# A change to a kernel

A Trainium2 kernel in Tile for eight cores. Each change is traced through the code before it is run; then its result is given, and at the end why.

## The inputs

From the reference program:

~~~python
D_MODEL = 1024
BATCH = 1
SEQ = 512
DEPTH = 1
D_PLE = 256
N_ATTN_HEADS = 8
HEAD_DIM = 64
D_ATTN = N_ATTN_HEADS * HEAD_DIM
N_GMLP_GROUPS = 8
GMLP_GROUP_DIM = 64
D_GMLP = N_GMLP_GROUPS * GMLP_GROUP_DIM
D_MIX = D_ATTN + D_GMLP
D_IN_PROJ = 3 * D_ATTN + 2 * D_GMLP
D_FF = 4 * D_MODEL
MOBA_BLOCK = 256
MOBA_TOPK = 3
Q_CHUNK = 128
GMLP_CHUNK = 128
ROPE_THETA = 500000.0
ROPE_DIM = HEAD_DIM // 4
NORM_EPS = 1e-6
NEG_INF = -1e30
kernel_name = "hymba_moba_gmlp_hybrid_layer"
_drawn_inputs = setup_float32
def setup_float32(seed: int = 0) -> dict:
    key = jax.random.key(0)
    ks = jax.random.split(key, 20)
    f32 = jnp.float32
    def nrm(k, shape, scale):
        return jax.random.normal(k, shape, f32) * scale
    def gain(k, shape):
        return 1.0 + 0.05 * jax.random.normal(k, shape, f32)
    return {
        "x": jax.random.normal(ks[0], (BATCH, SEQ, D_MODEL), f32),
        "p": jax.random.normal(ks[1], (DEPTH, BATCH, SEQ, D_PLE), f32),
        "mix_pre_g": gain(ks[2], (DEPTH, D_MODEL)),
        "w_in": nrm(ks[3], (DEPTH, D_MODEL, D_IN_PROJ), D_MODEL ** -0.5),
        "gmlp_ln_g": gain(ks[4], (DEPTH, D_GMLP)),
        "gmlp_ln_b": nrm(ks[5], (DEPTH, D_GMLP), 0.02),
        "w_s": nrm(ks[6], (DEPTH, N_GMLP_GROUPS, GMLP_CHUNK, GMLP_CHUNK), GMLP_CHUNK ** -0.5),
        "b_s": 1.0 + 0.1 * jax.random.normal(ks[7], (DEPTH, N_GMLP_GROUPS, GMLP_CHUNK), f32),
        "attn_out_g": gain(ks[8], (DEPTH, D_ATTN)),
        "gmlp_out_g": gain(ks[9], (DEPTH, D_GMLP)),
        "w_o": nrm(ks[10], (DEPTH, D_MIX, D_MODEL), D_MIX ** -0.5),
        "mix_post_g": gain(ks[11], (DEPTH, D_MODEL)),
        "mlp_pre_g": gain(ks[12], (DEPTH, D_MODEL)),
        "w_up": nrm(ks[13], (DEPTH, D_MODEL, D_FF), D_MODEL ** -0.5),
        "w_down": nrm(ks[14], (DEPTH, D_FF, D_MODEL), D_FF ** -0.5),
        "mlp_post_g": gain(ks[15], (DEPTH, D_MODEL)),
        "w_ple": nrm(ks[16], (DEPTH, D_PLE, D_MODEL), D_PLE ** -0.5),
        "w_ple_gate": nrm(ks[17], (DEPTH, D_MODEL, D_MODEL), D_MODEL ** -0.5),
        "b_ple_gate": nrm(ks[18], (DEPTH, D_MODEL), 0.02),
        "ple_post_g": gain(ks[19], (DEPTH, D_MODEL)),
    }
def setup_float32(seed=0):
    import zlib
    import numpy as np
    out = dict(_drawn_inputs(seed))
    spreads = {}
    factors = {}
    for name, (base, spread) in spreads.items():
        noise = np.random.default_rng([zlib.crc32(name.encode()), seed]).standard_normal(out[name].shape)
        drawn = base * np.exp(spread * noise) if base else spread * noise
        out[name] = __import__('jax').numpy.asarray(drawn.astype(out[name].dtype))
    for name, factor in factors.items():
        out[name] = (out[name] * factor).astype(out[name].dtype)
    return out
def setup_inputs():
    return {k: jnp.asarray(v).astype(jnp.bfloat16) for k, v in setup_float32(0).items()}
~~~

## The kernel

This version passes the check below.

~~~python
import numpy as np
import ml_dtypes
from concourse import mybir
import concourse.bass as bass
F32 = mybir.dt.float32
BF = mybir.dt.bfloat16
AF = mybir.ActivationFunctionType
ALU = mybir.AluOpType
AX = mybir.AxisListType
W8 = ("core_a", "core_b", "hbm")
G8 = [list(range(8))]
EPS = 1e-6
NEG = -1e30
def input_shard_spec():
    return {
        "gmlp_ln_g": (None, W8),
        "gmlp_ln_b": (None, W8),
        "w_s": (None, W8, None, None),
        "b_s": (None, W8, None),
        "w_up": (None, None, W8),
        "w_down": (None, W8, None),
    }
def _tables():
    pos = np.arange(512, dtype=np.float32)
    half = 8
    inv = np.float32(500000.0) ** (-np.arange(half, dtype=np.float32) / np.float32(half))
    ang = pos[:, None] * inv[None, :].astype(np.float32)
    cos, sin = np.cos(ang), np.sin(ang)
    c16 = np.concatenate([cos, cos], 1).reshape(4, 128, 16).transpose(1, 0, 2)
    s16 = np.concatenate([-sin, sin], 1).reshape(4, 128, 16).transpose(1, 0, 2)
    i = np.arange(128)
    quad = (i[:, None] % 32 == i[None, :] % 32).astype(np.float32)
    f32 = np.concatenate([c16.reshape(128, 64), s16.reshape(128, 64), quad], 1).astype(np.float32)
    ident = np.eye(128, dtype=np.float32)
    cmask = np.where(i[None, :] <= i[:, None], 0.0, NEG).astype(np.float32)
    tril_t = (i[:, None] <= i[None, :]).astype(np.float32)
    sel = np.zeros((128, 2, 32), np.float32)
    for r in range(8):
        for k in range(16):
            for m in range(2):
                sel[r * 16 + k, m, m * 16 + k] = 1
    ind = np.zeros((128, 2), np.float32)
    ind[:64, 0] = 1
    ind[64:, 1] = 1
    ones = np.zeros((128, 64), np.float32)
    ones[0] = 1
    qind = np.zeros((128, 128), np.float32)
    for q in range(4):
        qind[q, q * 32:(q + 1) * 32] = 1
    b16 = np.concatenate([cmask, tril_t, sel.reshape(128, 64), ones, ind, qind], 1).astype(ml_dtypes.bfloat16)
    return f32, b16, ident.astype(ml_dtypes.bfloat16)
def kernel(tc, ins, outs):
    nc = tc.nc
    out = outs[0]
    V, S, P, T, SP = nc.vector, nc.scalar, nc.gpsimd, nc.tensor, nc.sync
    f32np, b16np, idnp = _tables()
    f32d = nc.inline_tensor(f32np, name="tab_f32")
    b16d = nc.inline_tensor(b16np, name="tab_b16")
    idd = nc.inline_tensor(idnp, name="tab_id")
    E = mybir.EngineType
    with tc.sbuf_pool(name="sb", bufs=1) as sb, tc.psum_pool(name="ps", bufs=1) as psp:
        def st(shape, dt, name, bufs=1):
            return sb.tile(shape, dt, name=name, bufs=bufs)
        def pa(shape=(128, 512), dt=F32):
            return psp.tile(list(shape), dt, name="pa", tag="pa", bufs=4)
        def pt(shape, dt=BF):
            return psp.tile(list(shape), dt, name="pt", tag="pt", bufs=2)
        def pm(shape, dt=F32):
            return psp.tile(list(shape), dt, name="pm", tag="pm", bufs=1)
        def po(shape, dt=F32):
            return psp.tile(list(shape), dt, name="po", tag="po", bufs=1)
        xs = [st([128, 1024], BF, f"x{c}") for c in range(4)]
        win = st([128, 8, 5, 64], BF, "win")
        ident_t = st([128, 128], BF, "ident")
        cb = st([128, 514], BF, "cb")
        cf = st([128, 256], F32, "cf")
        gx = st([128, 8], BF, "gx")
        gst = st([24, 128], BF, "gst")
        ws = st([128, 128], BF, "ws")
        lng = st([128, 64], BF, "lng")
        lnb = st([128, 64], BF, "lnb")
        bsr = st([1, 128], BF, "bsr")
        G4 = st([4, 4, 256], BF, "G4")
        xr = st([64, 1024], BF, "xr")
        psb = st([64, 256], BF, "psb")
        wo = st([128, 8, 1024], BF, "wo")
        wup = st([128, 8, 512], BF, "wup")
        wdn = st([128, 4, 1024], BF, "wdn")
        wple = st([128, 2, 1024], BF, "wple")
        wgt = st([128, 8, 1024], BF, "wgt")
        def load_x(eng, c):
            eng.dma_start(out=xs[c][:], in_=ins["x"][0, c * 128:(c + 1) * 128, :])
        S.dma_start(out=ident_t[:], in_=idd[:])
        load_x(SP, 0)
        S.dma_start(out=gx[:], in_=ins["mix_pre_g"][0].rearrange("(p k) -> p k", k=8))
        load_x(S, 1)
        S.preload_act_table(AF.Gelu)
        pid_s = SP.partition_id()
        w5 = ins["w_in"][0].rearrange("(p kt) (b h d) -> p (kt b) h d", p=128, b=5, h=8)
        for a, b in ((0, 3), (3, 5), (5, 7), (7, 8)):
            SP.dma_start(out=win[:, a:b].rearrange("p k b d -> p (k b) d"),
                         in_=w5[:, a * 5:b * 5, bass.ds(pid_s, 1), :].rearrange("p b o d -> p b (o d)"))
        SP.dma_start(out=cf[:], in_=f32d[:])
        load_x(SP, 2)
        SP.dma_start(out=cb[:], in_=b16d[:])
        SP.dma_start(out=ws[:], in_=ins["w_s"][0, 0])
        load_x(SP, 3)
        P.dma_start(out=lnb[:], in_=ins["gmlp_ln_b"][0:1, :].broadcast_to([128, 64]))
        P.dma_start(out=bsr[:], in_=ins["b_s"][0, 0:1, :])
        P.dma_start(out=lng[:], in_=ins["gmlp_ln_g"][0:1, :].broadcast_to([128, 64]))
        def load_misc():
            P.dma_start(out=gst[8:16, 0:64], in_=ins["attn_out_g"][0].rearrange("(k p) -> k p", p=64))
            P.dma_start(out=gst[8:16, 64:128], in_=ins["gmlp_out_g"][0].rearrange("(k p) -> k p", p=64))
            P.dma_start(out=gst[16:24, :], in_=ins["mlp_post_g"][0].rearrange("(k p) -> k p", p=128))
            P.dma_start(out=gst[0:8, :], in_=ins["mlp_pre_g"][0].rearrange("(k p) -> k p", p=128))
            for j, nm_ in enumerate(("mix_post_g", "mlp_post_g", "ple_post_g", "b_ple_gate")):
                P.dma_start(out=G4[:, j, :], in_=ins[nm_][0].rearrange("(q f) -> q f", q=4))
        wov = ins["w_o"][0].rearrange("(b r d) n -> b d r n", b=2, d=64)
        def load_wo(b, r):
            SP.dma_start(out=wo[b * 64:(b + 1) * 64, r:r + 2, :], in_=wov[b, :, r:r + 2, :])
        def load_wo2(r):
            V.memset(wo[:, r:r + 2, 0:1], 0.0)
            load_wo(0, r)
            load_wo(1, r)
        def load_xr():
            V.memset(xr[:, 0:1], 0.0)
            for i in range(2):
                SP.dma_start(out=xr[i * 32:(i + 1) * 32, :], in_=ins["x"][0, bass.ds(pid_s * 32 + i * 256, 32), :])
        wupv = ins["w_up"][0].rearrange("(k p) n -> p k n", p=128)
        wdnv = ins["w_down"][0].rearrange("(k p) n -> p k n", p=128)
        wgtv = ins["w_ple_gate"][0].rearrange("(k p) n -> p k n", p=128)
        def load_wup(k):
            V.memset(wup[:, k:k + 2, 0:1], 0.0)
            SP.dma_start(out=wup[:, k:k + 2, :], in_=wupv[:, k:k + 2, :])
        def load_wdn(f):
            V.memset(wdn[:, f, 0:1], 0.0)
            SP.dma_start(out=wdn[:, f, :], in_=wdnv[:, f, :])
        def load_psb():
            for i in range(2):
                SP.dma_start(out=psb[i * 32:(i + 1) * 32, :], in_=ins["p"][0, 0, bass.ds(pid_s * 32 + i * 256, 32), :])
        def load_ple():
            V.memset(wple[:, :, 0:1], 0.0)
            for k in range(2):
                SP.dma_start(out=wple[:, k, :], in_=ins["w_ple"][0, k * 128:(k + 1) * 128, :])
        def load_wgt(k):
            V.memset(wgt[:, k, 0:1], 0.0)
            SP.dma_start(out=wgt[:, k, :], in_=wgtv[:, k, :])
        wz = st([128, 512], BF, "wz")
        V.memset(wz[:], 0.5)
        ident = ident_t[:]
        cmask = cb[:, 0:128]
        trilt = cb[:, 128:256]
        sel = cb[:, 256:320].rearrange("p (m c) -> p m c", m=2)
        ones1 = cb[0:1, 320:384]
        ind = cb[:, 384:386]
        qind = cb[0:4, 386:514]
        C16 = cf[:, 0:64].rearrange("p (c o d) -> p c o d", c=4, o=1)
        S16 = cf[:, 64:128].rearrange("p (c o d) -> p c o d", c=4, o=1)
        quad = cf[:, 128:256]
        nhalf = st([128, 4], F32, "nhalf")
        V.memset(nhalf[:], -0.5)
        H = range(2)
        st_src = [st([128, 2, 6], F32, f"st_src{i}") for i in H]
        st_all = [st([128, 8, 2, 6], F32, f"st_all{i}") for i in H]
        mixT = [st([128, 256], BF, f"mixT{i}") for i in H]
        mixA = [st([128, 8, 32], BF, f"mixA{i}") for i in H]
        hTm = [st([128, 8, 32], BF, f"hTm{i}") for i in H]
        hTa = [st([128, 8, 8, 32], BF, f"hTa{i}") for i in H]
        part = [st([128, 1024], BF, f"part{m}") for m in range(4)]
        pall = [st([128, 1024], BF, f"pall{m}") for m in range(4)]
        ob = [st([128, 256], BF, f"ob{i}") for i in H]
        oall = [st([128, 8, 256], BF, f"oall{i}") for i in H]
        opieces = {0: ((0, 128),), 1: tuple((q * 32, q * 32 + 32) for q in range(4))}
        so = [t[:] for t in st_all + mixA + hTa + pall] + [oall[i][a:b] for i in H for a, b in opieces[i]]
        with tc.collective(replica_groups=G8, shared_outs=so, sems=len(so)) as cc, \
                tc.manual_schedule(engines={E.PE, E.DVE, E.Activation}):
            sem_it = iter(cc.sems)
            def bcast(dst, src, **kw):
                sm = next(sem_it)
                inc = cc.remote_dma_broadcast_einops(dst, src, remote_sem=sm, **kw)
                return sm, inc
            def warm(n, wp=None):
                if wp is None:
                    wp = pa()[:]
                for _ in range(n):
                    T.matmul(wp, lhsT=wz[:, 0:wp.shape[0]], rhs=wz[:, 0:wp.shape[1]], start=True, stop=True)
            def v2(name, w=1, dt=F32):
                return [st([128, w], dt, f"{name}{i}") for i in H]
            ssx = v2("ssx", 2)
            ms = v2("ms", 2)
            rx = v2("rx", 2)
            A = [st([128, 2, 320], BF, f"A{i}") for i in H]
            qkT = [st([64, 2, 256], BF, f"qkT{i}") for i in H]
            uT = [st([128, 256], BF, f"uT{i}") for i in H]
            xT = [st([128, 8, 128], BF, f"xT{c}") for c in range(4)]
            gT = st([128, 24], F32, "gT")
            pj = {}
            tpx = {}
            def x_sq(c, eng):
                jk = st([128, 1024], BF, "jk", bufs=2)
                acc = ssx[c // 2][:, c % 2:c % 2 + 1]
                if eng is S:
                    S.activation(jk[:], xs[c][:], AF.Square, accum_out=acc)
                else:
                    eng.scalar_tensor_tensor(jk[:], xs[c][:], 1.0, xs[c][:], ALU.mult, ALU.mult, accum_out=acc)
            def x_tr(c):
                tpx[c] = pt([128, 8, 128]) if c < 2 else pa([128, 8, 128], BF)
                for k in range(8):
                    T.transpose(tpx[c][:, k, :], xs[c][:].rearrange("s (p k) -> s k p", k=8)[:, k, :], ident)
            def x_cp(c, a=0, b=8):
                if c >= 2:
                    V.tensor_copy(xT[c][:, a:b, :], tpx[c][:, a:b, :])
                    return
                V.tensor_tensor(xT[c][:, a:b, :], tpx[c][:, a:b, :],
                                gx[:, a:b].rearrange("p (k o) -> p k o", o=1).broadcast_to([128, b - a, 128]), ALU.mult)
            gxf = st([128, 8], F32, "gxf")
            win2 = st([128, 8, 320], BF, "win2")
            def fold(k):
                V.tensor_scalar(win2[:, k, :], win[:, k].rearrange("p b d -> p (b d)"), gxf[:, k:k + 1], None, ALU.mult)
            def x_r(i):
                V.tensor_scalar(ms[i][:], ssx[i][:], 1.0 / 1024, EPS, ALU.mult, ALU.add)
                P.tensor_tensor(rx[i][:], ms[i][:], nhalf[:, 0:2], ALU.pow)
            def x_r1(c):
                i, j = c // 2, slice(c % 2, c % 2 + 1)
                V.tensor_scalar(ms[i][:, j], ssx[i][:, j], 1.0 / 1024, EPS, ALU.mult, ALU.add)
                P.tensor_tensor(rx[i][:, j], ms[i][:, j], nhalf[:, 0:1], ALU.pow)
            def proj(ks, cs):
                for k in ks:
                    for c in cs:
                        T.matmul(pj[c][:], lhsT=xT[c][:, k, :], rhs=win[:, k].rearrange("p b d -> p (b d)") if c < 2 else win2[:, k, :],
                                 start=(k == 0), stop=(k == 7))
            def evac(c):
                if c >= 2:
                    S.activation(A[c // 2][:, c % 2, 0:192], pj[c][:, 0:192], AF.Copy, scale=rx[c // 2][:, c % 2:c % 2 + 1])
                    return
                V.tensor_scalar(A[c // 2][:, c % 2, 0:192], pj[c][:, 0:192], rx[c // 2][:, c % 2:c % 2 + 1], None, ALU.mult)
            def gelu(c):
                S.activation(A[c // 2][:, c % 2, 192:320], pj[c][:, 192:320], AF.Gelu, scale=rx[c // 2][:, c % 2:c % 2 + 1])
            rp = {}
            def rope(i):
                qk = A[i][:, :, 0:128].rearrange("p c (b d) -> p c b d", b=2)
                t1 = st([128, 2, 2, 16], F32, "t1", bufs=2)
                t2 = st([128, 2, 2, 16], F32, "t2", bufs=2)
                cs = slice(2 * i, 2 * i + 2)
                V.tensor_tensor(t1[:], qk[:, :, :, 0:16], C16[:, cs].broadcast_to([128, 2, 2, 16]), ALU.mult)
                V.tensor_tensor(t2[:, :, :, 0:8], qk[:, :, :, 8:16], S16[:, cs, :, 0:8].broadcast_to([128, 2, 2, 8]), ALU.mult)
                V.tensor_tensor(t2[:, :, :, 8:16], qk[:, :, :, 0:8], S16[:, cs, :, 8:16].broadcast_to([128, 2, 2, 8]), ALU.mult)
                rp[i] = (qk, t1, t2)
            def rope_b(i):
                qk, t1, t2 = rp[i]
                V.tensor_tensor(qk[:, :, :, 0:16], t1[:], t2[:], ALU.add)
            def stats(i):
                for j in H:
                    V.bn_stats(st_src[i][:, j, :], A[i][:, j, 256:320])
                sm, inc = bcast(st_all[i][:].rearrange("p r c s -> p r (c s)"), st_src[i][:].rearrange("p c s -> p (c s)"),
                                repeat="R p f -> S p R f")
                cc.wait_inc(sm, inc, acquire=[st_all[i][:]])
            qkp = {}
            def qk_tr(i):
                qps = pt([64, 2, 2, 128])
                for j in H:
                    for b in H:
                        T.transpose(qps[:, b, j, :], A[i][:, j, b * 64:(b + 1) * 64], ident)
                qkp[i] = qps
            def qk_cp(i):
                qps = qkp[i]
                V.tensor_scalar(qkT[i][:, 0, :], qps[:, 0].rearrange("p j d -> p (j d)"), 0.125, None, ALU.mult)
                V.tensor_copy(qkT[i][:, 1, :], qps[:, 1].rearrange("p j d -> p (j d)"))
            for i in H:
                V.memset(uT[i][0:64, :], 1.0)
            utp = {}
            def u_tr(i):
                ups = pt([128, 2, 128])
                for j in H:
                    T.transpose(ups[64:128, j, :], A[i][:, j, 192:256], ident)
                utp[i] = ups
            def u_cp(i):
                S.copy(uT[i][64:128, :], utp[i][64:128].rearrange("p j d -> p (j d)"))
            sps = {}
            def scores(c):
                sp = sps[c] = pa()
                qT = qkT[c // 2][:, 0, (c % 2) * 128:(c % 2 + 1) * 128]
                lo = 0
                if c >= 2:
                    T.matmul(sp[:, 0:256], lhsT=qT, rhs=qkT[0][:, 1, :], start=True, stop=False)
                    lo = 256
                n = (c + 1) * 128
                T.matmul(sp[:, lo:n], lhsT=qT, rhs=qkT[c // 2][:, 1, 0:n - lo], start=(c < 2), stop=False)
                T.matmul(sp[:, c * 128:n], lhsT=ident, rhs=cmask, start=False, stop=True)
            prs = [st([128, 512], BF, f"pr{c}") for c in range(4)]
            pTs = [st([128, 4, 128], BF, f"pT{c}") for c in range(4)]
            nms = [st([128, 1], F32, f"nms{c}") for c in range(4)]
            rss = [st([128, 1], F32, f"rss{c}") for c in range(4)]
            ris = [st([128, 1], F32, f"ris{c}") for c in range(4)]
            def mx(c):
                V.tensor_reduce(nms[c][:], sps[c][:, 0:(c + 1) * 128], AX.X, ALU.max, negate=True)
            def ex(c):
                n = (c + 1) * 128
                S.activation(prs[c][:, 0:n], sps[c][:, 0:n], AF.Exp, bias=nms[c][:, 0:1], accum_out=rss[c][:])
            def psc(c, eng):
                n = (c + 1) * 128
                V.reciprocal(ris[c][:], rss[c][:])
                eng.tensor_scalar(prs[c][:, 0:n], prs[c][:, 0:n], ris[c][:, 0:1], None, ALU.mult)
            def ptr(c, cp):
                pps = pt([128, 4, 128])
                for k in range(c + 1):
                    T.transpose(pps[:, k, :], prs[c][:, k * 128:(k + 1) * 128], ident)
                cp(pTs[c][:, 0:c + 1, :], pps[:, 0:c + 1, :])
            psM = {}
            wsT = st([128, 128], BF, "wsT")
            def ws_prep():
                wsT_ps = pt([128, 128])
                T.transpose(wsT_ps[:], ws[:], ident)
                V.tensor_tensor(wsT[:], wsT_ps[:], trilt, ALU.mult)
            def g_bias(i):
                psM[i] = po([128, 256])
                w2 = wsT[:].rearrange("p (o t) -> p o t", o=1).broadcast_to([128, 2, 128])
                b2 = bsr[:].rearrange("p (o t) -> p o t", o=1).broadcast_to([1, 2, 128])
                T.matmul(psM[i][64:128, :], lhsT=lnb[:], rhs=w2, start=True, stop=False)
                T.matmul(psM[i][64:128, :], lhsT=ones1, rhs=b2, start=False, stop=False)
            def pv(c):
                j = c % 2
                for k in range(c + 1):
                    T.matmul(psM[c // 2][0:64, j * 128:(j + 1) * 128], lhsT=A[k // 2][:, k % 2, 128:192], rhs=pTs[c][:, k, :], start=(k == 0), stop=(k == c))
            mv = [st([128, 2, 2], F32, f"mv{i}") for i in H]
            lv, rl = v2("lv", 2), v2("rl", 2)
            vn = [st([128, 2, 64], BF, f"vn{i}") for i in H]
            vg = [st([128, 2, 64], BF, f"vg{i}") for i in H]
            def aggr(i):
                for j in H:
                    V.bn_aggr(mv[i][:, j, :], st_all[i][:, :, j, :])
                V.tensor_scalar(lv[i][:], mv[i][:, :, 1], EPS, None, ALU.add)
                P.tensor_tensor(rl[i][:], lv[i][:], nhalf[:, 0:2], ALU.pow)
            def ln_apply(i):
                for j in H:
                    V.tensor_scalar(vn[i][:, j, :], A[i][:, j, 256:320], mv[i][:, j, 0:1], rl[i][:, j:j + 1], ALU.subtract, ALU.mult)
                V.tensor_tensor(vg[i][:], vn[i][:], lng[:].rearrange("p (o d) -> p o d", o=1).broadcast_to([128, 2, 64]), ALU.mult)
            def g_mm(i):
                for j in H:
                    T.matmul(psM[i][64:128, j * 128:(j + 1) * 128], lhsT=vg[i][:, j, :], rhs=wsT[:], start=False, stop=(j == 1))
            def mix_out(i):
                V.tensor_tensor(mixT[i][:], psM[i][:], uT[i][:], ALU.mult)
                sm, inc = bcast(mixA[i][:], mixT[i][:].rearrange("p (s f) -> p s f", s=8), rearrange="R p S f -> S p R f")
                cc.wait_inc(sm, inc, acquire=[mixA[i][:]])
            grow = [st([128, 256], F32, f"grow{j}") for j in range(3)]
            xmy = v2("xmy", 256)
            def gains():
                gT_ps2 = pt([128, 24])
                T.transpose(gT_ps2[:], gst[:], ident[0:24, 0:24])
                S.copy(gT[:], gT_ps2[:])
            def rows(j, alloc=pa):
                if j < 3:
                    gp = alloc([128, 256], F32)
                    T.matmul(gp[:], lhsT=qind, rhs=G4[:, j, :], start=True, stop=True)
                    S.copy(grow[j][:], gp[:])
                else:
                    i = j - 3
                    xp = alloc([128, 256], F32)
                    for q in range(4):
                        T.matmul(xp[q * 32:(q + 1) * 32, :], lhsT=ident[0:64, i * 32:(i + 1) * 32], rhs=xr[:, q * 256:(q + 1) * 256],
                                 start=True, stop=True)
                    S.copy(xmy[i][:], xp[:])
            mixG = [st([128, 8, 32], BF, f"mixG{i}") for i in H]
            sq = [st([128, 8, 32], BF, f"sq{i}") for i in H]
            mrag, rag = v2("mrag", 2), v2("rag", 2)
            psA, psB = {}, {}
            o1, o, og, h1 = v2("o1_", 256), v2("o_", 256), v2("og_", 256), v2("h1_", 256)
            h1b = v2("h1b_", 256, BF)
            h1T = [st([128, 8, 32], BF, f"h1T{i}") for i in H]
            ss1, m1, r1 = v2("ss1_"), v2("m1_"), v2("r1_")
            ss2, t2_, e2 = v2("ss2_"), v2("tt2_"), v2("e2_")
            jq = st([128, 256], BF, "jq")
            jv = st([128, 256], BF, "jv")
            def quad_sum(ss):
                pp = pm([128, 1])
                T.matmul(pp[:], lhsT=quad, rhs=ss, start=True, stop=True)
                return pp
            htp = {}
            def wo_a(i):
                if i == 0:
                    V.tensor_tensor(sq[i][:], mixA[i][:], mixA[i][:], ALU.mult)
                else:
                    S.activation(sq[i][:], mixA[i][:], AF.Square)
                V.tensor_tensor(mixG[i][:], mixA[i][:], gT[:, 8:16].rearrange("p (r o) -> p r o", o=1).broadcast_to([128, 8, 32]), ALU.mult)
            def wo_stat(i):
                rps = pm([128, 2])
                for r in range(8):
                    for q in range(4):
                        T.matmul(rps[q * 32:(q + 1) * 32, :], lhsT=sq[i][:, r, :], rhs=ind, start=(r == 0), stop=(r == 7))
                V.tensor_scalar(mrag[i][:], rps[:], 1.0 / 512, EPS, ALU.mult, ALU.add)
                P.tensor_tensor(rag[i][:], mrag[i][:], nhalf[:, 0:2], ALU.pow)
            def wo_mm(i):
                psA[i], psB[i] = pa([128, 256]), pa([128, 256])
                for r in range(8):
                    for q in range(4):
                        for b, ps in ((0, psA[i]), (1, psB[i])):
                            T.matmul(ps[q * 32:(q + 1) * 32, :], lhsT=mixG[i][b * 64:(b + 1) * 64, r, :],
                                     rhs=wo[b * 64:(b + 1) * 64, r, q * 256:(q + 1) * 256], start=(r == 0), stop=(r == 7))
            def wo_b(i):
                S.activation(o1[i][:], psA[i][:], AF.Copy, scale=rag[i][:, 0:1])
                V.scalar_tensor_tensor(o[i][:], psB[i][:], rag[i][:, 1:2], o1[i][:], ALU.mult, ALU.add)
                V.scalar_tensor_tensor(jv[:], o[i][:], 1.0, o[i][:], ALU.mult, ALU.mult, accum_out=ss1[i][:])
                P.tensor_tensor(og[i][:], o[i][:], grow[0][:], ALU.mult)
            def wo_c(i):
                pp = quad_sum(ss1[i][:])
                V.tensor_scalar(m1[i][:], pp[:], 1.0 / 1024, EPS, ALU.mult, ALU.add)
                P.tensor_tensor(r1[i][:], m1[i][:], nhalf[:, 0:1], ALU.pow)
            def wo_d1(i):
                V.scalar_tensor_tensor(h1b[i][:], og[i][:], r1[i][:, 0:1], xmy[i][:], ALU.mult, ALU.add)
                hps = pt([128, 2, 4, 32])
                for j in range(2):
                    T.transpose(hps[:, j].rearrange("p q i -> p (q i)"), h1b[i][:, j * 128:(j + 1) * 128], ident)
                htp[i] = hps
            def wo_d2(i):
                hps = htp[i]
                V.tensor_tensor(hTm[i][:].rearrange("p (q j) i -> p q j i", j=2), hps[:].rearrange("p j q i -> p q j i"),
                                gT[:, 0:8].rearrange("p (q j o) -> p q j o", q=4, o=1).broadcast_to([128, 4, 2, 32]), ALU.mult)
                S.copy(h1T[i][:].rearrange("p (q j) i -> p q j i", j=2), hps[:].rearrange("p j q i -> p q j i"))
                sm, inc = bcast(hTa[i][:].rearrange("p r k i -> p r (k i)"), hTm[i][:].rearrange("p k i -> p (k i)"), repeat="R p f -> S p R f")
                cc.wait_inc(sm, inc, acquire=[hTa[i][:]])
            def h1_a(i):
                V.scalar_tensor_tensor(h1[i][:], og[i][:], r1[i][:, 0:1], xmy[i][:], ALU.mult, ALU.add)
                V.scalar_tensor_tensor(jv[:], h1[i][:], 1.0, h1[i][:], ALU.mult, ALU.mult, accum_out=ss2[i][:])
            def h1_b(i):
                pp = quad_sum(ss2[i][:])
                V.tensor_scalar(t2_[i][:], pp[:], 1.0 / 1024, EPS, ALU.mult, ALU.add)
                V.scalar_tensor_tensor(e2[i][:], t2_[i][:], EPS, t2_[i][:], ALU.mult, ALU.mult)
            ple = v2("ple_", 256)
            pTt = st([128, 2, 64], BF, "pTt")
            ffT = st([128, 4, 4, 8, 16], BF, "ffT")
            def ple_tr():
                ppt = pt([128, 2, 64])
                for k in range(2):
                    T.transpose(ppt[:, k, :], psb[:, k * 128:(k + 1) * 128], ident[0:64, 0:64])
                V.tensor_copy(pTt[:], ppt[:])
            def ple_proj(i):
                plp = pa([128, 256])
                for k in range(2):
                    for q in range(4):
                        T.matmul(plp[q * 32:(q + 1) * 32, :], lhsT=pTt[:, k, i * 32:(i + 1) * 32], rhs=wple[:, k, q * 256:(q + 1) * 256],
                                 start=(k == 0), stop=(k == 1))
                S.activation(ple[i][:], plp[:], AF.Copy, scale=0.5)
            upp = {}
            def up_mm(i, f):
                ups = pa([128, 256])
                for k in range(8):
                    T.matmul(ups[:], lhsT=wup[:, k, f * 128:(f + 1) * 128], rhs=hTa[i][:, :, k, :], start=(k == 0), stop=(k == 7))
                upp[(i, f)] = ups
            def up_ev(i, f):
                ups = upp[(i, f)]
                rl1 = st([128, 256], F32, "relu", bufs=2)
                S.activation(rl1[:], ups[:], AF.Relu)
                rv = rl1[:].rearrange("p (r m k) -> p m r k", r=8, m=2)
                V.tensor_tensor(ffT[:, f, i * 2:i * 2 + 2], rv, rv, ALU.mult)
            def up(i, f):
                up_mm(i, f)
                up_ev(i, f)
            def down(m, h):
                dn = pa()
                for f in range(4):
                    T.matmul(dn[:], lhsT=ffT[:, f, m].rearrange("p r k -> p (r k)"),
                             rhs=wdn[:, f, h * 512:(h + 1) * 512], start=(f == 0), stop=(f == 3))
                (V.tensor_copy if h == 0 else S.copy)(part[m][:, h * 512:(h + 1) * 512], dn[:])
            def send(m):
                sm, inc = bcast(pall[m][:], part[m][:], rearrange="R (S i) f -> S (R i) f")
                cc.wait_inc(sm, inc, acquire=[pall[m][:]])
            yps, zps, yTp, zcp = {}, {}, {}, {}
            yg, h2, th, t4, tg = v2("yg_", 256), v2("h2_", 256), v2("th_", 256), v2("t4_", 256), v2("tg_", 256)
            zh, zc = v2("zh_", 256), v2("zc_", 256)
            yT = [st([128, 8, 32], BF, f"yT{i}") for i in H]
            ss3, m3, s3, ss4, m4, r4 = v2("ss3_"), v2("m3_"), v2("s3_"), v2("ss4_"), v2("m4_"), v2("r4_")
            def gate_mm(zp, lT, first, ks=range(8)):
                for k in ks:
                    for q in range(4):
                        T.matmul(zp[q * 32:(q + 1) * 32, :], lhsT=lT[:, k, :], rhs=wgt[:, k, q * 256:(q + 1) * 256],
                                 start=(first and k == 0), stop=(k == 7))
            def z_h(i):
                zp = pa([128, 256])
                T.matmul(zp[:], lhsT=qind, rhs=G4[:, 3, :], start=True, stop=False)
                gate_mm(zp, h1T[i], False)
                S.copy(zh[i][:], zp[:])
            def y_tr(i, mm):
                if mm == 0:
                    yTp[i] = po([128, 8, 32])
                    yps[i] = pt([128, 256], F32)
                for k in range(8):
                    T.matmul(yTp[i][:, k, mm * 16:(mm + 1) * 16], lhsT=pall[i * 2 + mm][:, k * 128:(k + 1) * 128],
                             rhs=sel[:, mm, mm * 16:(mm + 1) * 16], start=True, stop=True)
            def y_row(i, mm):
                for q in range(4):
                    T.matmul(yps[i][q * 32:(q + 1) * 32, :], lhsT=sel[:, mm, :], rhs=pall[i * 2 + mm][:, q * 256:(q + 1) * 256],
                             start=(mm == 0), stop=(mm == 1))
            def y_ev(i):
                V.tensor_tensor(yT[i][:], yTp[i][:], gT[:, 16:24].rearrange("p (k o) -> p k o", o=1).broadcast_to([128, 8, 32]), ALU.mult)
            def y_gate(i, ks=range(8)):
                if 0 in ks:
                    zcp[i] = pa([128, 256])
                gate_mm(zcp[i], yT[i], True, ks)
            def y_sq(i):
                S.activation(jq[:], yps[i][:], AF.Square, accum_out=ss3[i][:])
            def y_norm(i):
                pp = quad_sum(ss3[i][:])
                V.tensor_scalar(m3[i][:], pp[:], 1.0 / 1024, e2[i][:, 0:1], ALU.mult, ALU.add)
                P.tensor_tensor(s3[i][:], m3[i][:], nhalf[:, 0:1], ALU.pow)
                V.tensor_tensor(yg[i][:], yps[i][:], grow[1][:], ALU.mult)
                V.scalar_tensor_tensor(h2[i][:], yg[i][:], s3[i][:, 0:1], h1[i][:], ALU.mult, ALU.add)
            def p_sig(i):
                V.scalar_tensor_tensor(zc[i][:], zcp[i][:], s3[i][:, 0:1], zh[i][:], ALU.mult, ALU.add)
                S.activation(th[i][:], zc[i][:], AF.Tanh, scale=0.5)
                V.scalar_tensor_tensor(t4[i][:], th[i][:], 1.0, ple[i][:], ALU.add, ALU.mult)
                V.scalar_tensor_tensor(jv[:], t4[i][:], 1.0, t4[i][:], ALU.mult, ALU.mult, accum_out=ss4[i][:])
                V.tensor_tensor(tg[i][:], t4[i][:], grow[2][:], ALU.mult)
            def p_fin(i):
                pp = quad_sum(ss4[i][:])
                V.tensor_scalar(m4[i][:], pp[:], 1.0 / 1024, EPS, ALU.mult, ALU.add)
                P.tensor_tensor(r4[i][:], m4[i][:], nhalf[:, 0:1], ALU.pow)
                V.scalar_tensor_tensor(ob[i][:], tg[i][:], r4[i][:, 0:1], h2[i][:], ALU.mult, ALU.add)
                ov = out[0].rearrange("(i R r) (q f) -> i q r R f", R=8, i=2, q=4)
                sent = []
                for a, b in opieces[i]:
                    sent.append(bcast(oall[i][a:b], ob[i][a:b], repeat="R p f -> S p R f"))
                for (a, b), (sm, inc) in zip(opieces[i], sent):
                    cc.wait_inc(sm, inc, acquire=[oall[i][a:b]])
                    for q in range(a // 32, b // 32):
                        (SP if q % 2 == 0 or i == 0 else S).dma_start(out=ov[i, q], in_=oall[i][q * 32:(q + 1) * 32])
            pj[0], pj[1] = pa([128, 320]), pa([128, 320])
            wq = pm([128, 512])
            warm(5, wq[:])
            x_sq(0, S)
            x_tr(0)
            x_sq(1, S)
            x_cp(0, 0, 4)
            x_cp(0, 4, 8)
            x_r(0)
            load_misc()
            x_tr(1)
            proj(range(2), [0])
            x_cp(1, 0, 4)
            x_cp(1, 4, 8)
            V.tensor_copy(gxf[:], gx[:])
            for k in range(6):
                fold(k)
            proj(range(2), [1])
            for ks in ((2,), (3, 4), (5, 6), (7,)):
                proj(ks, [0])
                proj(ks, [1])
            warm(2, wq[:])
            evac(0)
            gelu(0)
            evac(1)
            load_wo2(0)
            gelu(1)
            x_sq(2, S)
            S.preload_act_table(AF.Exp)
            x_tr(2)
            warm(1, wq[:])
            rope(0)
            rope_b(0)
            stats(0)
            load_wo2(2)
            ws_prep()
            qk_tr(0)
            u_tr(0)
            warm(3, wq[:])
            u_cp(0)
            gains()
            fold(6)
            fold(7)
            qk_cp(0)
            scores(0)
            scores(1)
            x_cp(2, 0, 4)
            mx(0)
            ex(0)
            mx(1)
            load_wo2(4)
            ex(1)
            pj[2], pj[3] = pa([128, 320]), pa([128, 320])
            x_tr(3)
            proj(range(2), [2])
            rows(0, pm)
            warm(1)
            x_sq(3, S)
            psc(0, V)
            load_wo2(6)
            load_xr()
            aggr(0)
            psc(1, V)
            ptr(0, V.tensor_copy)
            x_cp(2, 4, 8)
            warm(1)
            ptr(1, V.tensor_copy)
            S.preload_act_table(AF.Gelu)
            g_bias(0)
            proj(range(2, 6), [2])
            x_r1(2)
            ln_apply(0)
            pv(0)
            pv(1)
            g_mm(0)
            mix_out(0)
            load_wup(0)
            x_r1(3)
            x_cp(3, 0, 4)
            x_cp(3, 4, 8)
            proj(range(6, 8), [2])
            proj(range(8), [3])
            evac(2)
            gelu(2)
            wo_a(0)
            load_wup(2)
            load_wup(4)
            load_wup(6)
            evac(3)
            gelu(3)
            S.preload_act_table(AF.Exp)
            wo_stat(0)
            wo_mm(0)
            rope(1)
            rope_b(1)
            stats(1)
            warm(1)
            qk_tr(1)
            u_tr(1)
            qk_cp(1)
            warm(1)
            scores(2)
            scores(3)
            wo_b(0)
            load_wdn(0)
            u_cp(1)
            mx(2)
            ex(2)
            wo_c(0)
            warm(2)
            rows(3, pt)
            mx(3)
            ex(3)
            wo_d1(0)
            psc(2, V)
            wo_d2(0)
            load_wdn(1)
            ptr(2, S.copy)
            warm(2)
            psc(3, V)
            aggr(1)
            load_wdn(2)
            ptr(3, V.tensor_copy)
            g_bias(1)
            warm(2)
            pv(2)
            pv(3)
            ln_apply(1)
            g_mm(1)
            mix_out(1)
            load_wdn(3)
            load_wgt(0)
            up_mm(0, 0)
            up_ev(0, 0)
            load_wgt(1)
            load_wgt(2)
            load_wgt(3)
            up_mm(0, 1)
            wo_a(1)
            wo_stat(1)
            wo_mm(1)
            up_ev(0, 1)
            up_mm(0, 2)
            wo_b(1)
            load_wgt(4)
            load_wgt(5)
            rows(4)
            up_mm(0, 3)
            up_ev(0, 2)
            load_wgt(6)
            wo_c(1)
            up_ev(0, 3)
            down(0, 0)
            wo_d1(1)
            wo_d2(1)
            load_wgt(7)
            down(0, 1)
            send(0)
            load_psb()
            load_ple()
            h1_a(0)
            down(1, 0)
            down(1, 1)
            send(1)
            h1_b(0)
            h1_a(1)
            rows(1)
            rows(2)
            up(1, 0)
            h1_b(1)
            up(1, 1)
            ple_tr()
            ple_proj(0)
            ple_proj(1)
            up(1, 2)
            up(1, 3)
            y_tr(0, 0)
            y_row(0, 0)
            y_tr(0, 1)
            y_row(0, 1)
            y_sq(0)
            y_ev(0)
            down(2, 0)
            y_norm(0)
            down(2, 1)
            send(2)
            down(3, 0)
            down(3, 1)
            send(3)
            z_h(0)
            y_gate(0)
            p_sig(0)
            y_tr(1, 0)
            y_row(1, 0)
            y_tr(1, 1)
            y_row(1, 1)
            y_ev(1)
            y_sq(1)
            z_h(1)
            p_fin(0)
            y_norm(1)
            y_gate(1)
            warm(6)
            p_sig(1)
            p_fin(1)
~~~

## The check

Each version is built for the chip and then run in the instruction-level simulator with its race detector on. The run must end, and the outputs must be finite and agree with the reference within bounds. A version can fail by a data race, a semaphore race, a deadlock, NaN or inf, wrong values, a read of memory that it has not written, or a refusal by the build. The simulator fills memory that was never written with NaN and refuses most reads of bytes that still belong to an earlier tile. Tile gives a tile its slot at its first write; tiles of one tag take their slots in the order in which the code first writes them, while other ready work may be reordered; a deadlock over slots is found when the kernel is built.

## Change 1, to the kernel above

~~~diff
--- before.py
+++ after.py
@@ -113,15 +113,17 @@
             P.dma_start(out=gst[8:16, 64:128], in_=ins["gmlp_out_g"][0].rearrange("(k p) -> k p", p=64))
             P.dma_start(out=gst[16:24, :], in_=ins["mlp_post_g"][0].rearrange("(k p) -> k p", p=128))
             P.dma_start(out=gst[0:8, :], in_=ins["mlp_pre_g"][0].rearrange("(k p) -> k p", p=128))
-            for j, nm_ in enumerate(("mix_post_g", "mlp_post_g", "ple_post_g", "b_ple_gate")):
-                P.dma_start(out=G4[:, j, :], in_=ins[nm_][0].rearrange("(q f) -> q f", q=4))
+            P.dma_start(out=G4[:, 0, :], in_=ins["mix_post_g"][0].rearrange("(q f) -> q f", q=4))
+        def load_g4():
+            V.memset(G4[:, 1:4, 0:1], 0.0)
+            for j, nm_ in ((1, "mlp_post_g"), (2, "ple_post_g"), (3, "b_ple_gate")):
+                SP.dma_start(out=G4[:, j, :], in_=ins[nm_][0].rearrange("(q f) -> q f", q=4))
         wov = ins["w_o"][0].rearrange("(b r d) n -> b d r n", b=2, d=64)
         def load_wo(b, r):
             SP.dma_start(out=wo[b * 64:(b + 1) * 64, r:r + 2, :], in_=wov[b, :, r:r + 2, :])
-        def load_wo2(r):
-            V.memset(wo[:, r:r + 2, 0:1], 0.0)
-            load_wo(0, r)
-            load_wo(1, r)
+        def load_wo1(b, r):
+            V.memset(wo[b * 64:(b + 1) * 64, r:r + 2, 0:1], 0.0)
+            load_wo(b, r)
         def load_xr():
             V.memset(xr[:, 0:1], 0.0)
             for i in range(2):
@@ -216,7 +218,7 @@
             gxf = st([128, 8], F32, "gxf")
             win2 = st([128, 8, 320], BF, "win2")
             def fold(k):
-                V.tensor_scalar(win2[:, k, :], win[:, k].rearrange("p b d -> p (b d)"), gxf[:, k:k + 1], None, ALU.mult)
+                (V if k < 6 else P).tensor_scalar(win2[:, k, :], win[:, k].rearrange("p b d -> p (b d)"), gxf[:, k:k + 1], None, ALU.mult)
             def x_r(i):
                 V.tensor_scalar(ms[i][:], ssx[i][:], 1.0 / 1024, EPS, ALU.mult, ALU.add)
                 P.tensor_tensor(rx[i][:], ms[i][:], nhalf[:, 0:2], ALU.pow)
@@ -498,16 +500,21 @@
                 gate_mm(zcp[i], yT[i], True, ks)
             def y_sq(i):
                 S.activation(jq[:], yps[i][:], AF.Square, accum_out=ss3[i][:])
-            def y_norm(i):
+            def y_norm1(i):
                 pp = quad_sum(ss3[i][:])
                 V.tensor_scalar(m3[i][:], pp[:], 1.0 / 1024, e2[i][:, 0:1], ALU.mult, ALU.add)
                 P.tensor_tensor(s3[i][:], m3[i][:], nhalf[:, 0:1], ALU.pow)
+            def y_norm2(i):
                 V.tensor_tensor(yg[i][:], yps[i][:], grow[1][:], ALU.mult)
                 V.scalar_tensor_tensor(h2[i][:], yg[i][:], s3[i][:, 0:1], h1[i][:], ALU.mult, ALU.add)
-            def p_sig(i):
+            def y_norm(i):
+                y_norm1(i)
+                y_norm2(i)
+            def p_sig1(i):
                 V.scalar_tensor_tensor(zc[i][:], zcp[i][:], s3[i][:, 0:1], zh[i][:], ALU.mult, ALU.add)
                 S.activation(th[i][:], zc[i][:], AF.Tanh, scale=0.5)
                 V.scalar_tensor_tensor(t4[i][:], th[i][:], 1.0, ple[i][:], ALU.add, ALU.mult)
+            def p_sig2(i):
                 V.scalar_tensor_tensor(jv[:], t4[i][:], 1.0, t4[i][:], ALU.mult, ALU.mult, accum_out=ss4[i][:])
                 V.tensor_tensor(tg[i][:], t4[i][:], grow[2][:], ALU.mult)
             def p_fin(i):
@@ -538,7 +545,7 @@
             x_cp(1, 0, 4)
             x_cp(1, 4, 8)
             V.tensor_copy(gxf[:], gx[:])
-            for k in range(6):
+            for k in range(8):
                 fold(k)
             proj(range(2), [1])
             for ks in ((2,), (3, 4), (5, 6), (7,)):
@@ -546,144 +553,145 @@
                 proj(ks, [1])
             warm(2, wq[:])
             evac(0)
+            load_wo1(0, 0)
             gelu(0)
             evac(1)
-            load_wo2(0)
+            load_wo1(1, 0)
             gelu(1)
-            x_sq(2, S)
             S.preload_act_table(AF.Exp)
             x_tr(2)
-            warm(1, wq[:])
             rope(0)
             rope_b(0)
+            load_wo1(0, 2)
             stats(0)
-            load_wo2(2)
+            load_wo1(1, 2)
             ws_prep()
             qk_tr(0)
             u_tr(0)
-            warm(3, wq[:])
             u_cp(0)
-            gains()
-            fold(6)
-            fold(7)
             qk_cp(0)
+            load_wo1(0, 4)
+            warm(1, wq[:])
             scores(0)
             scores(1)
             x_cp(2, 0, 4)
             mx(0)
+            load_wo1(1, 4)
             ex(0)
             mx(1)
-            load_wo2(4)
+            load_wo1(0, 6)
             ex(1)
             pj[2], pj[3] = pa([128, 320]), pa([128, 320])
+            gains()
             x_tr(3)
             proj(range(2), [2])
             rows(0, pm)
-            warm(1)
+            x_sq(2, S)
             x_sq(3, S)
             psc(0, V)
-            load_wo2(6)
-            load_xr()
+            load_wo1(1, 6)
+            psc(1, V)
             aggr(0)
-            psc(1, V)
             ptr(0, V.tensor_copy)
             x_cp(2, 4, 8)
             warm(1)
             ptr(1, V.tensor_copy)
             S.preload_act_table(AF.Gelu)
             g_bias(0)
-            proj(range(2, 6), [2])
+            proj(range(2, 5), [2])
             x_r1(2)
             ln_apply(0)
             pv(0)
             pv(1)
+            x_r1(3)
+            x_cp(3, 0, 4)
             g_mm(0)
             mix_out(0)
+            load_xr()
             load_wup(0)
-            x_r1(3)
-            x_cp(3, 0, 4)
             x_cp(3, 4, 8)
-            proj(range(6, 8), [2])
-            proj(range(8), [3])
+            proj(range(5, 8), [2])
+            proj(range(4), [3])
             evac(2)
             gelu(2)
             wo_a(0)
             load_wup(2)
             load_wup(4)
             load_wup(6)
+            wo_stat(0)
+            wo_mm(0)
+            proj(range(4, 8), [3])
+            wo_b(0)
+            load_wdn(0)
             evac(3)
             gelu(3)
             S.preload_act_table(AF.Exp)
-            wo_stat(0)
-            wo_mm(0)
             rope(1)
+            wo_c(0)
             rope_b(1)
             stats(1)
             warm(1)
             qk_tr(1)
             u_tr(1)
+            u_cp(1)
+            rows(3)
+            wo_d1(0)
+            wo_d2(0)
+            load_wdn(1)
             qk_cp(1)
-            warm(1)
+            warm(2)
             scores(2)
             scores(3)
-            wo_b(0)
-            load_wdn(0)
-            u_cp(1)
             mx(2)
+            load_wdn(2)
             ex(2)
-            wo_c(0)
+            mx(3)
+            load_wdn(3)
+            load_wgt(0)
+            ex(3)
+            psc(2, V)
+            load_wgt(1)
             warm(2)
-            rows(3, pt)
-            mx(3)
-            ex(3)
-            wo_d1(0)
-            psc(2, V)
-            wo_d2(0)
-            load_wdn(1)
             ptr(2, S.copy)
-            warm(2)
+            aggr(1)
+            load_wgt(2)
+            up_mm(0, 0)
             psc(3, V)
-            aggr(1)
-            load_wdn(2)
+            up_ev(0, 0)
             ptr(3, V.tensor_copy)
             g_bias(1)
-            warm(2)
+            up_mm(0, 1)
             pv(2)
             pv(3)
             ln_apply(1)
             g_mm(1)
             mix_out(1)
-            load_wdn(3)
-            load_wgt(0)
-            up_mm(0, 0)
-            up_ev(0, 0)
-            load_wgt(1)
-            load_wgt(2)
             load_wgt(3)
-            up_mm(0, 1)
+            load_g4()
+            up_ev(0, 1)
+            load_wgt(4)
+            up_mm(0, 2)
             wo_a(1)
+            load_wgt(5)
             wo_stat(1)
             wo_mm(1)
-            up_ev(0, 1)
-            up_mm(0, 2)
+            up_ev(0, 2)
+            up_mm(0, 3)
             wo_b(1)
-            load_wgt(4)
-            load_wgt(5)
+            load_wgt(6)
+            load_wgt(7)
             rows(4)
-            up_mm(0, 3)
-            up_ev(0, 2)
-            load_wgt(6)
             wo_c(1)
             up_ev(0, 3)
             down(0, 0)
             wo_d1(1)
             wo_d2(1)
-            load_wgt(7)
             down(0, 1)
             send(0)
             load_psb()
             load_ple()
             h1_a(0)
+            z_h(0)
             down(1, 0)
             down(1, 1)
             send(1)
@@ -691,6 +699,7 @@
             h1_a(1)
             rows(1)
             rows(2)
+            z_h(1)
             up(1, 0)
             h1_b(1)
             up(1, 1)
@@ -712,19 +721,22 @@
             down(3, 0)
             down(3, 1)
             send(3)
-            z_h(0)
             y_gate(0)
-            p_sig(0)
+            p_sig1(0)
             y_tr(1, 0)
             y_row(1, 0)
+            warm(1)
             y_tr(1, 1)
             y_row(1, 1)
             y_ev(1)
             y_sq(1)
-            z_h(1)
+            p_sig2(0)
+            y_gate(1, range(2))
+            y_norm1(1)
             p_fin(0)
-            y_norm(1)
-            y_gate(1)
+            y_norm2(1)
+            y_gate(1, range(2, 8))
             warm(6)
-            p_sig(1)
+            p_sig1(1)
+            p_sig2(1)
             p_fin(1)
~~~

### Trace

1. Hunks in order.
- `load_misc`: only `G4[:, 0, :]` stays on the Pool queue. The new `load_g4` does a DVE memset of `G4[:, 1:4, 0:1]`, then three SP loads.
- `load_wo2` becomes `load_wo1(b, r)`: memset and load of one 64-partition half of `wo`.
- `fold(6)` and `fold(7)` go to Pool and are called early.
- `y_norm` splits in two, `p_sig` splits in two.
- Body: `x_sq(2)`, `gains`, `load_xr` and `x_cp(3)` move. `proj` is cut into (2..5), (5..8) for c=2 and (0..4), (4..8) for c=3.
- Body: `wo_stat(0)`/`wo_mm(0)`/`wo_b(0)` run before the end of `proj([3])`. `rows(3)` uses `pa` instead of `pt`. `wo_d1(0)`/`wo_d2(0)` precede `qk_cp(1)`. `up_mm(0, *)` is interleaved earlier.
- Tail: `z_h` moves up, `y_gate(1)` is split in two, and some `warm` calls change.

2. Who writes G4 before its readers? `rows(0, pm)` reads j=0, written in `load_misc`. `rows(1)`, `rows(2)` and both `z_h` (j=3) stand after `load_g4()`, which follows `mix_out(1)`. The first of them, `z_h(0)`, follows `h1_a(0)`. The three loads cover j=1, 2, 3 in full, 4 partitions by 256, so every byte has a writer. The memset and each load overlap at element 0, and Tile orders that write pair.

3. `wo` coverage. The calls are (0,0), (1,0), (0,2), (1,2), (0,4), (1,4), (0,6), (1,6): eight, each filling `r:r+2` for one half. All of r=0..7 and both halves are written before `wo_mm(0)`. The b=1 memset starts at partition 64 over 64 partitions, a quadrant boundary.

4. Is `fold` on Pool legal? Its operands are `win`, `win2` and `gxf`, all SBUF, so the Trainium skill's rule on PSUM that GpSimd cannot touch it is not met. The operation is a multiply by a [128,1] fp32 scalar, and `gxf` is written by `V.tensor_copy(gxf[:], gx[:])` just before. The output slices k=6,7 are read by `proj(range(5, 8), [2])` and later by c=3. Those are PE reads of Pool writes, a cross-engine dependency that Tile tracks. Sharing a port with DVE costs time only.

5. `proj` coverage. For c=2: range(2), 2..5, 5..8, so k=0..7 once each, start at k=0 and stop at k=7. For c=3: 0..4 and 4..8. Between them `wo_stat(0)` writes the `pm` bank and `wo_mm(0)` writes two other `pa` tiles. Could a `start` there clear the partial sum of `pj[3]`? A clear covers one bank, and live tiles hold separate banks, so it cannot.

6. Tag `pa`, four slots, by first write. `pj0`, `pj1` are released by evac/gelu 0 and 1. Then `tpx[2]`, `sps[0]`, `sps[1]`: three live. `ex(0)` and `ex(1)` free two. `tpx[3]` and `pj2` make three, and `warm(1)` is a fourth with no reader. `x_cp(2, 4, 8)` frees `tpx[2]`, and the two halves of `x_cp(3)` free `tpx[3]` before `pj3` is first written. Then `pj2` goes after `gelu(2)`, so `wo_mm(0)` gives `pj3`, `psA`, `psB`: three. After `wo_b(0)` and `gelu(3)` none is live. `rows(3)` takes one and `S.copy` frees it. `scores(2)`, `scores(3)`: two, freed by `ex`. Later the peak is `up_mm(0,2)`, `psA`, `psB`, and then `up_mm(0,3)` after `up_ev(0,2)`: three. `rows(4)` comes after `wo_b(1)`. No wait loops back.

7. Tag `pt`, two slots. At `wo_d1(0)` the tile from `qk_tr(1)` is still unread, because `qk_cp(1)` now stands after `wo_d2(0)`. Is there a cycle? If slots were handed out in strict rotation, the third tile `hps` would need the slot of `qkp[1]`. PE would wait on `qk_cp(1)`, which is behind `wo_d2(0)` on DVE, which reads `hps`: a deadlock. With a free pool, `hps` takes the slot of `utp[1]`, freed by `u_cp(1)`, which now precedes it.

8. Which is it? The passing kernel decides. There `pa` goes `pj0, pj1, tpx2, sps0, sps1, tpx3, pj2`. Rotation would put `pj2` on the slot of `tpx2`, whose last read `x_cp(2, 4, 8)` stands on DVE behind `ptr(0, V.tensor_copy)`, whose transposes stand on PE behind `proj(range(2), [2])`. That would be a deadlock, yet that version passes. Slots therefore come from what is free. Step 7 closes with `u_cp(1)`, two live tiles at most.

9. The rest of `pt`: `ws_prep`, `qk_tr(0)`, `u_tr(0)`, then `u_cp(0)` and `qk_cp(0)`, and only then `gains`. `ptr(2)` finds both slots free after `qk_cp(1)`. `wo_d1(1)`, `ple_tr` and `yps` read back before the next but one.

10. Tags with one slot. `pm`: the last `wq` use is the `warm(1, wq[:])` before `scores(0)`; `rows(0, pm)` follows. In the tail, `y_norm1(1)` reads its `pp` into `m3` before `p_fin(0)` takes the next. `po`: `yTp[0]` is read by `y_ev(0)` before `y_tr(1, 0)`. Both are in order.

11. Moved reads. `gains` is before `wo_a(0)`, the first use of `gT`. `load_xr` is before `rows(3)`, which writes `xmy[0]` before `wo_d1(0)`. `x_sq(2)` and `x_sq(3)` come before `x_r1(2)` and `x_r1(3)`. `z_h(0)` needs `h1T[0]` from `wo_d2(0)` and `wgt` k=0..7, all called before `rows(4)`. `z_h(1)` follows `wo_d2(1)`. `wdn` 0..3 and `wup` are all loaded before their matmuls.

12. Split tail. `y_gate(1, range(2))` allocates, since 0 is in the range, and starts at k=0. `range(2, 8)` does not allocate again and stops at k=7. `s3[1]` is made in `y_norm1(1)`, before `y_norm2(1)` and `p_sig1(1)`. `ss4[0]` and `tg[0]` come from `p_sig2(0)` ahead of `p_fin(0)`. `jv` is written only on DVE, as scratch.

13. Semaphores. The broadcasts go stats0, mix0, stats1, hTa0, mix1, hTa1, send0..3, then 1 + 4 output pieces: 15 of 15 in `so`, in the former order and the same on every core. Each destination is still written once. `up_mm(0, 0)` now blocks PE before `ptr(3)`, but it waits only on `wo_d2(0)`, which depends on nothing later.

14. Activation tables. `Square` now runs under the Exp set. The Trainium skill on ScalarE says a pass of the compiler back end puts a load before every activation that needs one, and the kernel already ran `x_sq(3)` there. `wo_b(0)` puts only a `Copy` between `gelu(2)` and `gelu(3)`.

15. Weighing. No fault was found. The riskiest new access is the `hps` tile of `wo_d1(0)` written while `qkp[1]` is unread. It is closed by `u_cp(1)` ahead of it and the free-slot behaviour that step 8 derives. The next is the Pool `fold`, whose operands are all in SBUF. The forecast is a pass.

Verdict before the run: it passes the check (chance of passing: 86 in 100).

### Result

The version passed the check.

## Why change 1 passed

A near version deadlocked:

~~~text
concourse.bass_interp.DeadlockException: Deadlock detected!
Tile pt_663 (needed by I-664, InstMatmult from kernel.py::414) is waiting for a slot of tag 'pt' (without tag= or offset=, a tile's tag is its name) of pool 'ps' (bufs=2); all of that tag's slots are held by pt_648, pt_653.
If the tiles on a line above must be live at the same time, raise bufs= for their tag or give some of them another tag.
Core 0, ins I-665, InstMatmult from kernel.py::414 deadlocked waiting for instruction I-664, InstMatmult from kernel.py::414 to start in instruction I-665
[cut]
~~~

From that version to this one:

~~~diff
--- before.py
+++ after.py
@@ -634,4 +634,5 @@
             qk_tr(1)
             u_tr(1)
+            u_cp(1)
             rows(3)
             wo_d1(0)
@@ -639,5 +640,4 @@
             load_wdn(1)
             qk_cp(1)
-            u_cp(1)
             warm(2)
             scores(2)
~~~

The tightest place is tag `pt`, with two slots. `qk_tr(1)` and `u_tr(1)` fill both. The change moves `wo_d1(0)`, which writes a third tile `hps`, ahead of `qk_cp(1)`. PE, DVE and Activation keep code order under `tc.manual_schedule`, so a slot must be freed by a read issued before `wo_d2(0)`. `u_cp(1)`, now directly after `u_tr(1)`, is that read: its `S.copy` empties `utp[1]` and `hps` takes the slot. `qkp[1]` keeps the other until `qk_cp(1)`.

The near version had `u_cp(1)` after `qk_cp(1)`. Its message says pt_663 waits while pt_648 and pt_653 hold all slots; line 414 is the `T.transpose` into `hps` in `wo_d1`, so pt_663 is `hps`, and by code order the holders are `qkp[1]` and `utp[1]`. Both releases stood behind readers of `hps`: `qk_cp(1)` behind the `V.tensor_tensor` of `wo_d2(0)`, `u_cp(1)` behind its `S.copy(h1T[i]...)`.

The deciding rule, from the message, is that a tile waits while all slots of its tag are held; the engine order comes from the code. In the earlier passing kernel both `qk_cp(1)` and `u_cp(1)` preceded `wo_d1(0)`.

Elsewhere, the `wo` halves, `G4` rows and `proj` ranges are complete before their reads.

On a chip. No chip run of this version is shown, and a pass in the simulator leaves that open.

The trace in hindsight. The forecast was right. Step 7 decided it, naming the three `pt` tiles and `u_cp(1)`; step 8 supported it by showing that strict rotation would have deadlocked the earlier passing kernel at `pj2`. The near version's message agrees, and this pass settles the doubt about rotation.

Step 13 is false in "it waits only on `wo_d2(0)`": `up_mm(0, 0)` also reads `wup`, loaded by `load_wup(0)`, `load_wup(2)`, `load_wup(4)` and `load_wup(6)`. All four are called earlier, so its conclusion stands. Its 15 broadcasts against 15 entries of `so` recount correctly. Step 1 is false in placing `wo_b(0)` before the end of the c=3 projection: the body calls it directly after `proj(range(4, 8), [3])`, and only `wo_stat(0)` and `wo_mm(0)` stand before that call. No later step rests on it. No step rested on left-out lines.

To carry over. When a reordering puts a new tile of a two-slot tag between two transposes and their copies, check that at least one copy is issued, on its own engine, before the first reader of the new tile.
